# A change to a kernel

A Trainium2 kernel in raw Bass. Each change is traced through the code before it is run; then its result is given, and at the end why.

## The inputs

From the reference program:

~~~python
D_MODEL = 1024
BATCH = 1
SEQ = 1024
DEPTH = 2
DEC_BATCH = 1
DEC_SEQ = 256
PAST_LEN = 128
N_MIXERS = 2
N_CONV_LAYERS = (DEPTH + 1) // 2
N_ATTN_LAYERS = DEPTH // 2
CONV_WIDTH = 31
N_HEADS = 16
HEAD_DIM = D_MODEL // N_HEADS
N_KV_HEADS = 4
GROUP = N_HEADS // N_KV_HEADS
WINDOW = 128
BLOCK = 128
D_FF = 2752
FFN_CONV_WIDTH = 3
LN_EPS = 1e-5
NEG_BIG = -1e30
DEEPNORM_ALPHA = (2.0 * DEPTH) ** 0.25
DEEPNORM_BETA = (8.0 * DEPTH) ** -0.25
kernel_name = "hybrid_conformer_swa_convffn_encoder"
_drawn_inputs = setup_inputs
def setup_inputs(seed: int = 0) -> dict:
    key = jax.random.key(seed)
    ks = jax.random.split(key, 32)
    D, F, KVD = D_MODEL, D_FF, N_KV_HEADS * HEAD_DIM
    nA, nB = N_CONV_LAYERS, N_ATTN_LAYERS
    def nrm(k, shape, scale):
        return jax.random.normal(k, shape, jnp.float32) * scale
    def gain(k, shape):
        return 1.0 + nrm(k, shape, 0.02)
    beta = DEEPNORM_BETA
    w_k = nrm(ks[10], (nB, D, KVD), D ** -0.5)
    w_v = nrm(ks[11], (nB, D, KVD), D ** -0.5 * beta)
    return {
        "x_prompt": nrm(ks[0], (BATCH, SEQ, D), 1.0),
        "x_sample": nrm(ks[1], (DEC_BATCH, DEC_SEQ, D), 1.0),
        "conv_w_pw1": nrm(ks[2], (nA, D, 2 * D), D ** -0.5),
        "conv_b_pw1": nrm(ks[3], (nA, 2 * D), 0.02),
        "conv_w_dw": nrm(ks[4], (nA, CONV_WIDTH, D), CONV_WIDTH ** -0.5),
        "conv_b_dw": nrm(ks[5], (nA, D), 0.02),
        "conv_norm_g": gain(ks[6], (nA, D)),
        "conv_norm_b": nrm(ks[7], (nA, D), 0.02),
        "conv_w_pw2": nrm(ks[8], (nA, D, D), D ** -0.5 * beta),
        "conv_b_pw2": nrm(ks[9], (nA, D), 0.02),
        "attn_w_q": nrm(ks[12], (nB, D, N_HEADS * HEAD_DIM), D ** -0.5),
        "attn_w_kv": jnp.concatenate([w_k, w_v], axis=-1),
        "attn_w_o": nrm(ks[13], (nB, N_HEADS * HEAD_DIM, D), D ** -0.5 * beta),
        "attn_sink": nrm(ks[14], (nB, N_HEADS), 0.5),
        "ffn_w_up": nrm(ks[15], (DEPTH, D, 2 * F), D ** -0.5),
        "ffn_w_dw": nrm(ks[16], (DEPTH, FFN_CONV_WIDTH, 2 * F), FFN_CONV_WIDTH ** -0.5),
        "ffn_b_dw": nrm(ks[17], (DEPTH, 2 * F), 0.02),
        "ffn_w_down": nrm(ks[18], (DEPTH, F, D), F ** -0.5 * beta),
        "ln_mix_g": gain(ks[19], (DEPTH, D)),
        "ln_mix_b": nrm(ks[20], (DEPTH, D), 0.02),
        "ln_ffn_g": gain(ks[21], (DEPTH, D)),
        "ln_ffn_b": nrm(ks[22], (DEPTH, D), 0.02),
    }
def setup_inputs(seed=0):
    import zlib
    import numpy as np
    out = dict(_drawn_inputs(seed))
    spreads = {}
    factors = {'conv_b_pw1': 8.0,
     'conv_b_dw': 6.591,
     'conv_norm_g': 22.647,
     'conv_norm_b': 24.206,
     'conv_b_pw2': 21.607,
     'attn_sink': 8.0,
     'ffn_b_dw': 6.666}
    for name, (base, spread) in spreads.items():
        noise = np.random.default_rng([zlib.crc32(name.encode()), seed]).standard_normal(out[name].shape)
        drawn = base * np.exp(spread * noise) if base else spread * noise
        out[name] = __import__('jax').numpy.asarray(drawn.astype(out[name].dtype))
    for name, factor in factors.items():
        out[name] = (out[name] * factor).astype(out[name].dtype)
    return out
~~~

## The kernel

This version passes the check below. Parts that the changes do not touch are left out, as marked.

~~~python
from contextlib import ExitStack
import concourse.bass as bass
from concourse import mybir
F32 = mybir.dt.float32
F32R = mybir.dt.float32r
I32 = mybir.dt.int32
ALU = mybir.AluOpType
ACT = mybir.ActivationFunctionType
AX_X = mybir.AxisListType.X
P = 128
HALF = 512
RAW = 4
RING = 8
# ... lines 14 to 18 left out
    def one(self):
        self.n += 1
        return 1
    def now(self):
        return self.loop + self.n
    def rounds(self, engine, count, body, per_round):
        body(0, True)
        before = self.n
# ... lines 27 to 31 left out
def trunk(nc, w, out_prompt, out_sample, residual_dram):
    D = w["x_prompt"].shape[2]
    S0, S1 = w["x_prompt"].shape[1], w["x_sample"].shape[1]
    T = S0 + S1
    TT = T // P
    KT = D // P
    T0 = S0 // P
    TAPS = w["conv_w_dw"].shape[1]
    PAD = TAPS // 2
    NKV = 4
    NH = w["attn_sink"].shape[1]
    GROUP = NH // NKV
    HD = D // NH
    KVD = NKV * HD
    F = w["ffn_w_down"].shape[1]
    FT = F // P
    FR = F - FT * P
    DEPTH = w["ffn_w_up"].shape[0]
    NORMS = 2 * DEPTH - 1
    PE_TAPS = 8
    ALPHA = (2.0 * DEPTH) ** 0.25
# ... lines 53 to 55 left out
    CHUNKS = [(0, HALF), (HALF, HALF), (S0, S1)]
    assert S0 == 2 * HALF and S1 <= HALF and FR == 64 and D == 2 * HALF and HD == 64
    GROUPS = (FT - 1) // 2
    assert 2 * GROUPS + 1 == FT and GROUPS % 2 == 0
    CONV_COLS = 2 * FT + 1
# ... lines 61 to 64 left out
    N_FFN = GROUPS * 12 + 10
    B_KV = B_FFN0 + N_FFN
    B_Q = B_KV + 8
# ... lines 68 to 70 left out
    FFN_BASE = [B_FFN0, B_FFN1]
    with ExitStack() as ctx:
        def sb(name, shape, dt=F32, where=ctx):
            return where.enter_context(nc.sbuf_tensor(name, shape, dt))
        def sem(name):
            return ctx.enter_context(nc.semaphore(name))
        XH = sb("x_hi", [P, KT, T], F32R)
# ... lines 78 to 80 left out
        WH = sb("w_hi", [P, RING, HALF], F32R)
        WL = sb("w_lo", [P, RING, HALF], F32R)
# ... lines 83 to 86 left out
        stats = sb("stats", [P, 2, 2, 6])
# ... lines 88 to 109 left out
        with ExitStack() as a:
            gain = sb("gain_rows", [P, D], where=a)
            shift = sb("shift_rows", [P, D], where=a)
            HH = sb("h_hi", [P, 2, T], F32R, where=a)
            HL = sb("h_lo", [P, 2, T], F32R, where=a)
            gu_raw = sb("gate_up_raw", [P, 2, 1 + S0 + 1 + S1 + 1], where=a)
            g_conv = sb("gate_conv", [P, HALF + 1], where=a)
            u_conv = sb("up_conv", [P, HALF + 1], where=a)
        with ExitStack() as a:
            sb("gain_below", [P, D], where=a)
# ... lines 120 to 132 stand in the diff
            srec = sb("one_over_denominator", [P, 3, GROUP], where=a)
        conv = y[:].rearrange("p t d -> p (t d)").rearrange("p (k t) -> p k t", k=KT)
        act_out = y[:, TT - 2:TT, :].rearrange("p b (k t) -> p b k t", t=P)
        q_sb = conv
        bank = [ctx.enter_context(nc.psum_tensor(f"bank{i}", [P, HALF], F32)) for i in range(8)]
        raw_landed = [sem(f"raw_landed{i}") for i in range(RAW)]
        piece_hi = sem("piece_hi")
        piece_split = sem("piece_split")
# ... lines 141 to 148 left out
        vec_step = sem("vec_step")
        act_passed = sem("act_passed")
        turned = sem("tile_turned")
        turned_hi = sem("turned_hi")
        turned_lo = sem("turned_lo")
# ... lines 154 to 169 left out
        std_ready = sem("std_ready")
        conv_var = sem("conv_variances_ready")
# ... lines 172 to 177 stand in the diff
        res_step = sem("residual_step")
        residual_done = sem("residual_done")
        out_stored = sem("out_stored")
        res_stored = sem("residual_stored")
        res_landed = [sem(f"res_landed{i}") for i in range(TT)]
        proj_done = sem("proj_done")
        proj_kept = sem("proj_kept")
        ffn_up = sem("ffn_up_done")
# ... lines 186 to 191 left out
        down_kept = sem("ffn_down_kept")
        qkv_done = sem("qkv_done")
        qkv_kept = sem("qkv_kept")
# ... lines 195 to 211 left out
        residual_rows = [residual_dram[t * P:(t + 1) * P, :] for t in range(TT)]
        def cols(t):
            return slice(t * P, (t + 1) * P)
# ... lines 215 to 302 left out
        N_TABLE_DMAS = 8 * DEPTH + 6 + 2 * NORMS
        V_TAPS = TAPS - PE_TAPS
# ... lines 305 to 312 stand in the diff
        CONV_CHUNKS = [(0, HALF - 1, 0), (HALF - 1, HALF + 1, HALF - 1), (S0, S1, S0 + 1)]
        RAW_COL = [1, 1 + HALF, 1 + S0 + 1]
        def norm_vectors(ln):
            which, layer = ("mix", "ffn")[ln % 2], ln // 2
            return w[f"ln_{which}_g"][layer:layer + 1, :], w[f"ln_{which}_b"][layer:layer + 1, :]
        def ffn_before(layer):
            return 3 * FT_ALL * layer, N_DOWN * layer
        def bank_before(m):
# ... lines 321 to 326 stand in the diff
            pool.memset(ident[:], 0.0).then_inc(pool_step, step.one())
            pool.wait_ge(pool_step, step.now())
# ... lines 329 to 331 left out
            def split(p, landed_value, used_value):
                pool.wait_ge(raw_landed[p % RAW], landed_value)
                if used_value is not None:
                    pool.wait_ge(piece_used, used_value)
                pool.sem_inc(pool_passed, 1)
                pool.tensor_copy(WH[:, p % RING, :], raw[:, p % RAW, :]).then_inc(piece_hi, 1)
# ... lines 338 to 386 left out
        def _(pe):
            owed = [False]
            def product(out, left, right, first, last, uses=0):
                mm = pe.matmul(out, left[0], right[0], start=first, stop=False)
                if owed[0]:
                    mm.then_inc(piece_used, 1)
                pe.matmul(out, left[0], right[1], start=False, stop=False)
                owed[0] = bool(uses)
                return pe.matmul(out, left[1], right[0], start=False, stop=last)
# ... lines 396 to 399 left out
            def wblock(p, k):
                s = (p + k // 4) % RING
                c = slice((k % 4) * P, (k % 4 + 1) * P)
                return WH[:, s, c], WL[:, s, c]
# ... lines 404 to 415 stand in the diff
            for t in range(TT):
                pe.wait_ge(x_landed[t], 16)
                turn_tile(0, t)
            pe.wait_ge(consts_ready, 3)
            pe.wait_ge(tables_landed, 16 * N_TABLE_DMAS)
            for layer in range(DEPTH):
                for tap in range(4):
                    o = (4 * layer + tap) * CONV_COLS
                    mm = pe.transpose(bank[0][:, o:o + CONV_COLS], ffn_rows[:, layer, tap, :],
                                      ident[0:CONV_COLS, 0:CONV_COLS])
            mm.then_inc(tab_turned, 1)
            for k in range(KT):
                mm = pe.transpose(bank[1][:, k * TAPS:(k + 1) * TAPS], conv_rows[:, cols(k)],
                                  ident[0:TAPS, 0:TAPS])
            mm.then_inc(tab_turned, 1)
            n = (5 + 2 * NORMS) * KT
            pe.transpose(bank[2][:, 0:n], chan_rows[:, :], ident[0:n, 0:n]).then_inc(tab_turned, 1)
            def back_tile(t):
                pe.wait_ge(cn_ready, t + 1)
                if t >= 2:
                    pe.wait_ge(silu_ready, t - 1)
                for k in range(KT):
# ... lines 438 to 446 stand in the diff
            def conv_taps(c, i, first):
                pe.wait_ge(diag_ready, i * 2 + c + 1)
                pe.wait_ge(glu_lo_ready, i * 2 + c + 1)
                for ch, (c0, n) in enumerate(CHUNKS):
                    u = 3 * c + ch
                    if not first or u >= 2:
                        pe.wait_ge(acc_ready, i * 6 + u - 1)
                    for j in range(PE_TAPS):
                        at = GLU_COL[ch] - PAD + V_TAPS + j
                        mm = product(bank[6 + u % 2][:, 0:n], (diag[:, 0, j, :], diag[:, 1, j, :]),
# ... lines 457 to 477 left out
            for t in range(TT):
                if t >= 2:
                    pe.wait_ge(ct_kept, t - 1)
                for k in range(KT):
# ... lines 482 to 487 stand in the diff
                            p = base + n * KT + k
                            pe.wait_ge(piece_split, p + 1)
                            for t in range(t0, t1):
# ... lines 491 to 496 stand in the diff
                                if k == KT - 1:
# ... lines 498 to 503 stand in the diff
                back_tile(t)
            pe.wait_ge(silu_lo, BLOCKS[0][1])
            out_projection(B_PW2, 0, lambda k: back_tile(BLOCKS[0][1] + k) if BLOCKS[0][1] + k < TT else None)
# ... lines 507 to 522 stand in the diff
                    if not first or m >= 4:
                        pe.wait_ge(down_kept, d0 + m - 3 + i * 40)
                    for j in range(2):
                        q = p + 2 * n + j
                        r = rows[j]
                        mm = product(bank[4 + m % 4][:, :], (HH[0:r, j, cols(t)], HL[0:r, j, cols(t)]),
                                     (WH[0:r, q % RING, :], WL[0:r, q % RING, :]),
                                     j == 0, j == 1, uses=(t == TT - 1))
                    mm.then_inc(down_done, 1)
# ... lines 532 to 543 left out
                pe.wait_ge(piece_split, p + 6)
                for ch, (c0, n) in enumerate(CHUNKS):
                    pe.wait_ge(ffn_raw, f0 + s + 3 + ch - 1)
                    b = 2 * ((s + 3 + ch) % 2)
                    for k in range(KT):
                        mm = product(bank[b][:, 0:n], wblock(p + 4, k), xpart(k, c0, n),
# ... lines 550 to 601 stand in the diff
                half = slice(par * HD, (par + 1) * HD)
                for r in range(GROUP):
                    u = GROUP * i + r
                    if u >= 3:
                        pe.wait_ge(score_kept, u - 2)
                    pe.matmul(bank[SCORE_BANKS[u % 3]][:, 0:len(kb) * P], q_sb[half, GROUP * rr + r, cols(n)],
                              k_sb[half, rr, kb[0] * P:(kb[-1] + 1) * P], start=True, stop=True
                              ).then_inc(score_done, 1)
            pe.wait_ge(qkv_kept, unit)
            for i in range(3):
                scores(i)
            for i, (n, rr, par) in enumerate(ATT):
# ... lines 614 to 618 left out
                for j in range(len(kb)):
                    for r in range(GROUP):
                        mm = pe.transpose(bank[2 + j][:, cols(r)], probs[:, i % 3, r, cols(j)], ident[:])
                    mm.then_inc(probs_turned, 1)
# ... lines 623 to 627 left out
                for j, b in enumerate(kb):
                    pe.wait_ge(probs_T_kept, KEYS_TO[i] + j + 1)
                    pe.matmul(bank[5 + i % 2][0:HD, :], v_sb[:, b, g * HD:(g + 1) * HD],
                              probsT[:, (KEYS_TO[i] + j) % 2, :], start=(j == 0), stop=(j == len(kb) - 1)
# ... lines 632 to 639 stand in the diff
                body(0, True)
                with act.Fori(1, count) as i:
# ... lines 642 to 644 left out
            for layer in range(DEPTH):
# ... lines 646 to 659 left out
            for ln in range(NORMS):
                for j, vec in enumerate(norm_vectors(ln)):
                    row = 5 + 2 * ln + j
# ... lines 663 to 673 stand in the diff
                    ins = act.activation(rows[:], rows[:], ACT.Copy, scale=ALPHA)
                ins.then_inc(gains_ready, 1)
            def deviation(ln, t):
                act.wait_ge(var_ready, TT * ln + t + 1)
                act.activation(std[:, t:t + 1], mv[:, t, 1:2], ACT.Sqrt, bias=eps[:, 0:1]).then_inc(std_ready, 1)
            def keep_tile(ln, t):
                for half in range(2):
                    act.wait_ge(turned, 2 * (TT * (ln + 1) + t) + half + 1)
# ... lines 682 to 701 stand in the diff
                act.sem_inc(act_passed, 1)
                for part, table in enumerate((tap_hi[:].bitcast(F32), tap_lo[:])):
                    for j in range(PE_TAPS):
                        ins = act.activation(diag[:, part, j, :], ident[:], ACT.Copy,
                                             scale=table[:, bass.ds(i * 2 + c, 1), j])
                ins.then_inc(diag_ready, 1)
# ... lines 708 to 735 left out
            for t in range(TT):
# ... lines 737 to 740 left out
                ins.then_inc(ct_kept, 1)
            act.wait_ge(conv_var, TT)
            act.activation(std[:, :], mv[:, :, 1], ACT.Sqrt, bias=eps[:, 0:1]).then_inc(conv_std, 1)
            for t in range(TT):
# ... lines 745 to 747 left out
                for k in range(KT):
                    ins = act.activation(act_out[:, t % 2, k, :], bank[4 + 2 * (t % 2) + k // 4][:, cols(k % 4)],
                                         ACT.Silu, bias=chan[:, 2, k:k + 1], scale=chan[:, 1, k:k + 1])
# ... lines 751 to 772 stand in the diff
                    if not first or s >= 3:
                        act.wait_ge(ffn_conv, f0 + s - (1 if ch == 0 else 2) + i * 12)
                    for part in range(1 if narrow else 2):
                        ins = act.activation(gu_raw[:, part, col:col + n], bank[2 * (s % 2) + part][:, 0:n],
                                             ACT.Copy)
                    ins.then_inc(ffn_raw, 1)
                    act.wait_ge(ffn_gc, f0 + s + 1 + i * 12)
                    n, rows = CONV_CHUNKS[ch][1], FR if narrow else P
                    act.activation(g_conv[0:rows, 0:n], g_conv[0:rows, 0:n], ACT.Silu).then_inc(ffn_silu, 1)
                def two_groups(i, first):
                    for s in range(12):
                        chunk(i, s, s % 3, first)
                rounds(GROUPS // 2, two_groups)
                if layer + 1 == DEPTH:
                    act.wait_ge(residual_done, TT * use)
# ... lines 788 to 803 stand in the diff
                            act.wait_ge(ln_ready, TT * use + t)
                            act.dma_start(out_rows[t - 1], y[:, t - 1, :]).then_inc(out_stored, 16)
                    act.wait_ge(ln_ready, TT * use + TT)
                    act.dma_start(out_rows[TT - 1], y[:, TT - 1, :]).then_inc(out_stored, 16)
                    act.wait_ge(out_stored, 16 * TT)
            ffn(0, 1)
            unit = 0
# ... lines 811 to 823 stand in the diff
                    keep(q_sb[:, c, c0:c0 + n], n, scale=HD ** -0.5)
            def exponentials(i):
# ... lines 826 to 828 left out
                for r in range(GROUP):
                    act.activation(probs[:, b, r, 0:nk], probs[:, b, r, 0:nk], ACT.Exp,
                                   bias=nmax[:, b, r:r + 1], accum_out=ssum[:, b, r:r + 1])
# ... lines 832 to 834 left out
            for i, (n, rr, par) in enumerate(ATT):
                for j in range(len(key_blocks(n))):
# ... lines 837 to 840 left out
                    act.activation(probsT[:, u % 2, :], bank[2 + j][:, :], ACT.Copy).then_inc(probs_T_kept, 1)
                act.wait_ge(av_done, KEYS_TO[i + 1])
                act.activation(XH[par * HD:(par + 1) * HD, GROUP * rr:GROUP * (rr + 1), cols(n)],
                               bank[5 + i % 2][0:HD, :].rearrange("p (k t) -> p k t", t=P), ACT.Copy
# ... lines 845 to 848 left out
            for t in range(TT):
# ... lines 850 to 859 stand in the diff
            vs = Count()
            def keep_lo(use, t):
                for half in range(2):
# ... lines 863 to 871 stand in the diff
            def norm_stats(ln, t, written):
                dve.wait_ge(*written)
                for half in range(2):
                    dve.bn_stats(stats[:, t % 2, half, :], y[:, t, half * HALF:(half + 1) * HALF]
                                 ).then_inc(vec_step, vs.one())
                dve.wait_ge(vec_step, vs.now())
                dve.bn_aggr(mv[:, t, :], stats[:, t % 2, :, :]).then_inc(var_ready, 1)
            def norm_apply(ln, t, last=False):
                dve.wait_ge(std_ready, TT * ln + t + 1)
                dve.reciprocal(rstd[:, t:t + 1], std[:, t:t + 1]).then_inc(vec_step, vs.one())
                dve.wait_ge(vec_step, vs.now())
                dve.wait_ge(var_ready, TT * ln + t + 1)
                ins = dve.tensor_scalar(y[:, t, :], y[:, t, :], mv[:, t, 0:1], rstd[:, t:t + 1], ALU.subtract,
                                        ALU.mult)
                if last:
                    ins.then_inc(vec_step, vs.one())
                    dve.wait_ge(gains_landed, GAINS_BY[ln])
                    dve.wait_ge(vec_step, vs.now())
                    dve.tensor_tensor(y[:, t, :], y[:, t, :], gain[:], ALU.mult).then_inc(vec_step, vs.one())
                    dve.wait_ge(vec_step, vs.now())
                    ins = dve.tensor_tensor(y[:, t, :], y[:, t, :], shift[:], ALU.add)
                ins.then_inc(ln_ready, 1)
            def residual_tile(r, t):
                dve.wait_ge(gains_ready, r + 1)
                dve.tensor_tensor(y[:, t, :], y[:, t, :], gain[:], ALU.mult).then_inc(res_step, 1)
                dve.wait_ge(res_step, TT * r + t + 1)
                dve.tensor_tensor(y[:, t, :], y[:, t, :], shift[:], ALU.add).then_inc(residual_done, 1)
# ... lines 899 to 976 left out
            def conv_norm(t):
                dve.tensor_scalar(normed[:, t, :], normed[:, t, :], mv[:, t, 0:1], rstd[:, t:t + 1],
                                  ALU.subtract, ALU.mult).then_inc(cn_ready, 1)
# ... lines 980 to 982 left out
            for t in range(TT):
# ... lines 984 to 1021 stand in the diff
                for col in (0, 1 + S0, 1 + S0 + 1 + S1):
                    dve.memset(gu_raw[:, :, col:col + 1], 0.0).then_inc(vec_step, vs.one())
                dve.wait_ge(vec_step, vs.now())
                def conv3(out, part, ch, col, last_sem, rows=P):
                    _, n, a0 = CONV_CHUNKS[ch]
                    tab = lambda tap: ffn_tab[:, layer, tap, col]
                    dve.tensor_scalar(out[:, 0:n], gu_raw[:, part, a0:a0 + n], tab(0), tab(3), ALU.mult,
                                      ALU.add).then_inc(vec_step, vs.one())
# ... lines 1030 to 1055 left out
                def add_down(i, m, t, n):
                    dve.wait_ge(down_done, d0 + m + 1 + i * 40)
                    half = slice(n * HALF, (n + 1) * HALF)
                    dve.tensor_tensor(y[:, t, half], y[:, t, half], bank[4 + m % 4][:], ALU.add
                                      ).then_inc(down_kept, 1)
                def two_groups(i, first):
                    for g in range(2):
                        for f in range(2):
# ... lines 1064 to 1071 stand in the diff
                            for t in range(TT):
                                add_down(i, 20 * g + TT * n + t, t, n)
                vs.rounds(dve, GROUPS // 2, two_groups, 72)
                s = 6 * GROUPS
                for ch in range(3):
                    chunk(0, s + ch, ch, 0, FT - 1, d0 + 20 * GROUPS)
                for ch in range(3):
                    n = CONV_CHUNKS[ch][1]
                    dve.wait_ge(ffn_raw, f0 + s + 3 + ch + 1)
                    conv3(g_conv, 0, ch, slice(2 * FT, 2 * FT + 1), ffn_conv)
                    dve.wait_ge(ffn_conv, f0 + s + 3 + ch + 1)
# ... lines 1083 to 1102 stand in the diff
            dve.scalar_tensor_tensor(out=dist[:], in0=dist[:], scalar=-1.0, in1=dist[:], op0=ALU.mult,
                                     op1=ALU.max).then_inc(vec_step, vs.one())
            dve.wait_ge(vec_step, vs.now())
            def biased_scores(i):
                n, rr, par = ATT[i]
                kb = key_blocks(n)
                nk, d0, b = len(kb) * P, (kb[0] - n + 1) * P, i % 3
# ... lines 1110 to 1142 left out
            def heads_low(i):
# ... lines 1144 to 1146 left out
                dve.tensor_tensor(XL[where], bank[5 + i % 2][0:HD, :].rearrange("p (k t) -> p k t", t=P),
                                  XH[where].bitcast(F32), ALU.subtract).then_inc(av_lo, 1)
# ... lines 1149 to 1151 left out
            for i in range(len(ATT)):
                if i + 1 < len(ATT):
                    normalise(i + 1)
                if i + 3 < len(ATT):
                    biased_scores(i + 3)
# ... lines 1157 to 1163 stand in the diff
        "ffn_w_up", "ffn_w_dw", "ffn_b_dw", "ffn_w_down", "ln_mix_g", "ln_mix_b", "ln_ffn_g", "ln_ffn_b"]
def kernel(**inputs):
# ... lines 1166 to 1184 left out
~~~

## The check

Each version is built for the chip and then run in the instruction-level simulator with its race detector on. The run must end, and the outputs must be finite and agree with the reference within bounds. A version can fail by a data race, a semaphore race, a deadlock, NaN or inf, wrong values, a read of memory that it has not written, or a refusal by the build. The simulator fills memory that was never written with NaN and refuses most reads of bytes that still belong to an earlier tile.

## Change 1, to the kernel above

~~~diff
--- before.py
+++ after.py
@@ -120,13 +120,15 @@
             sb("shift_below", [P, D], where=a)
             pw2_bias = sb("pw2_bias_rows", [P, D], where=a)
         with ExitStack() as a:
-            sb("below", [P, 2 * D + 4 * T], where=a)
-            scaled_tile = sb("gained_tile", [P, 2, KT, P], where=a)
+            sb("below_first", [P, 2 * D + T], where=a)
+            scaled_tile = [sb("gained_tile0", [P, KT, P], where=a)]
+            sb("below_second", [P, 2 * T - D], where=a)
+            scaled_tile.append(sb("gained_tile1", [P, KT, P], where=a))
         with ExitStack() as a:
             k_sb = sb("k", [P, NKV // 2, T], where=a)
-            v_sb = sb("v", [P, TT, KVD], where=a)
             probs = sb("probs", [P, 3, GROUP, 3 * P], where=a)
             probsT = sb("probs_T", [P, 2, GROUP * P], where=a)
+            v_sb = sb("v", [P, TT, KVD], where=a)
             nmax = sb("minus_max", [P, 3, GROUP], where=a)
             sexp = sb("sink_exp", [P, 3, GROUP], where=a)
             ssum = sb("exp_sum", [P, 3, GROUP], where=a)
@@ -172,6 +174,7 @@
         conv_std = sem("conv_deviations_ready")
         var_ready = sem("var_ready")
         gains_landed = sem("gains_landed")
+        bias_landed = sem("bias_landed")
         ln_ready = sem("ln_ready")
         gained = sem("gained")
         gains_ready = sem("gains_ready")
@@ -305,8 +308,9 @@
         FT_ALL = FT + 1
         N_DOWN = 20 * (GROUPS + 1)
         N_PROJ = 2 * TT
-        GAINS_BY = [48, 80, 112, 144]
-        TURN_BANK = [4, 4, 0, 4]
+        GAINS_BY = [32, 64, 96, 128]
+        TURN_BANK = [[4, 6] * (TT // 2), [0, 2, 2, 4, 6] + [4, 6, 4, 6, 4], [0] * TT,
+                     [0, 2, 2, 4, 6] + [4, 6, 4, 6, 4]]
         TILES_TO = [(c0 + n) // P for c0, n in CHUNKS]
         GLU_COL = [PAD, PAD + HALF, PAD + S0 + PAD]
         H_CHUNK = [0 if (t + 1) * P < HALF else 1 if t < T0 else 2 for t in range(TT)]
@@ -321,6 +325,30 @@
             same = [b for b in range(m) if b % TT % 8 == m % TT % 8]
             return same[-1] if same else None
         BLOCKS = [(0, 4), (4, 8), (8, TT)]
+        H_TILE = [min(t * P // HALF, 2) for t in range(TT)]
+        def steps(text):
+            out = []
+            for item in text.split(","):
+                what, j = item.split()
+                out.append((what, tuple(int(v) for v in j.split(".")) if "." in j else int(j)))
+            return out
+        END_ORDER = steps("down 0, down 1, down 2, down 3, down 4, down 5, turn 0, turn 1, turn 2, "
+                          "turn 3, down 6, down 7, k 0.0, turn 4, turn 5, down 8, down 9, k 1.0, turn 6, "
+                          "turn 7, v 0, v 1, turn 8, v 2, v 3, turn 9, k 0.1, k 1.1, v 4, v 5, v 6, v 7, "
+                          "k 0.2, k 1.2, v 8, v 9")
+        END_ORDER_V = steps("add 0, add 1, add 2, add 3, stats 0, stats 1, norm 0, stats 2, norm 1, stats 3, "
+                            "norm 2, add 4, add 5, norm 3, low 0, stats 4, low 1, stats 5, norm 4, low 2, "
+                            "norm 5, low 3, add 6, add 7, stats 6, stats 7, norm 6, low 4, norm 7, low 5, "
+                            "add 8, add 9, stats 8, stats 9, norm 8, low 6, norm 9, low 7, low 8, low 9")
+        END_ORDER_S = steps("dev 0, dev 1, dev 2, dev 3, high 0, high 1, dev 4, high 2, dev 5, high 3, dev 6, "
+                            "dev 7, k 0.0, high 4, high 5, dev 8, dev 9, k 1.0, high 6, high 7, v 0, v 1, "
+                            "high 8, v 2, v 3, high 9, k 0.1, k 1.1, v 4, v 5, v 6, v 7, k 0.2, k 1.2, v 8, v 9")
+        PROJ_ORDER_V = steps("add 0, add 1, add 2, add 3, stats 0, stats 1, norm 0, stats 2, norm 1, stats 3, "
+                             "norm 2, norm 3, add 4, add 5, add 6, add 7, low 0, low 1, stats 4, low 2, "
+                             "stats 5, norm 4, add 8, add 9, low 3, norm 5, stats 6, stats 7, norm 6, norm 7, "
+                             "low 4, stats 8, low 5, stats 9, norm 8, low 6, norm 9, low 7, low 8, low 9")
+        PROJ_ORDER_S = steps("dev 0, dev 1, dev 2, dev 3, high 0, high 1, dev 4, high 2, dev 5, high 3, dev 6, "
+                             "dev 7, high 4, dev 8, high 5, dev 9, high 6, high 7, high 8, high 9")
         @block.gpsimd
         def _(pool):
             step = Count()
@@ -404,12 +432,16 @@
             def xpart(k, c0, n):
                 return XH[:, k, c0:c0 + n], XL[:, k, c0:c0 + n]
             def turn_tile(use, t):
+                before = [s for s in range(t) if TURN_BANK[use][s] == TURN_BANK[use][t]]
+                if use > 0:
+                    pe.wait_ge(ln_ready, TT * (use - 1) + t + 1)
+                    if before:
+                        pe.wait_ge(gained, TT * (use - 1) + before[-1] + 1)
                 for half in range(2):
-                    b = 2 * TT * use + 2 * t + half
-                    if b >= 4:
-                        pe.wait_ge(turned_lo, b - 3)
+                    if use == 0 and before:
+                        pe.wait_ge(turned_lo, 2 * before[-1] + half + 1)
                     for j in range(4):
-                        mm = pe.transpose(bank[TURN_BANK[use] + b % 4][:, cols(j)],
+                        mm = pe.transpose(bank[TURN_BANK[use][t] + half][:, cols(j)],
                                           y[:, t, cols(4 * half + j)], ident[:])
                     mm.then_inc(turned, 1)
             pe.wait_ge(consts_ready, 2)
@@ -438,9 +470,10 @@
                     mm = pe.transpose(bank[4 + 2 * (t % 2) + k // 4][:, cols(k % 4)], normed[:, t, cols(k)],
                                       ident[:])
                 mm.then_inc(cn_turned, 1)
-            def pair_chunk(p, left, right, c0, n, last_chunk):
+            def pair_chunk(p, left, right, c0, n, last_chunk, between={}):
                 for b, q in ((left, p), (right, p + UNIT)):
                     for k in range(KT):
+                        between.get(KT * (q > p) + k, lambda: None)()
                         mm = product(bank[b][:, 0:n], wblock(q, k), xpart(k, c0, n),
                                      k == 0, k == KT - 1, uses=last_chunk and k % 4 == 3)
                 return mm
@@ -482,6 +515,8 @@
                     mm = pe.transpose(bank[2 * (t % 2) + k // 4][:, cols(k % 4)], conv[:, k, cols(t)], ident[:])
                 mm.then_inc(ct_turned, 1)
             def out_projection(base, use, between=None):
+                norm = 2 * use
+                turns = {(4, 4): 0, (4, 6): 1, (8, 0): 2, (8, 4): 3}
                 for n in range(2):
                     for t0, t1 in BLOCKS:
                         for k in range(KT):
@@ -491,6 +526,8 @@
                                 before = bank_before(n * TT + t)
                                 if k == 0 and before is not None:
                                     pe.wait_ge(proj_kept, N_PROJ * use + before + 1)
+                                if k == 0 and n == 1 and t == 8:
+                                    pe.wait_ge(gained, TT * norm + 1)
                                 mm = product(bank[t % 8][:, :], xpart(k, t * P, P),
                                              (WH[:, p % RING, :], WL[:, p % RING, :]),
                                              k == 0, k == KT - 1, uses=(t == TT - 1))
@@ -498,6 +535,10 @@
                                     mm.then_inc(proj_done, 1)
                             if between and n == 0 and t0 == 0:
                                 between(k)
+                            if n == 1 and (t0, k) in turns:
+                                if turns[t0, k] == 3:
+                                    pe.wait_ge(proj_kept, N_PROJ * use + TT + 6)
+                                turn_tile(norm + 1, turns[t0, k])
                         if between and n == 0 and t0 == 0:
                             pe.wait_ge(silu_lo, TT)
             for t in range(BLOCKS[0][1]):
@@ -507,16 +548,24 @@
             def ffn(layer, use):
                 base = FFN_BASE[layer]
                 f0, d0 = ffn_before(layer)
+                later = [{2: 4, 8: 5, 14: 6}, {2: 8, 4: 9}]
+                def turns_between(s):
+                    return {step: (lambda t=t: turn_tile(use, t)) for step, t in later[s].items()}
                 def up_tile(p, i, s0, first):
                     for ch, (c0, n) in enumerate(CHUNKS):
                         s = s0 + ch
+                        if first and s == 0:
+                            pe.wait_ge(proj_kept, N_PROJ * (layer + 1))
+                        if first and s == 1:
+                            turn_tile(use, 7)
                         if first and s < 3:
                             pe.wait_ge(turned_lo, 2 * (TT * use + TILES_TO[ch]))
                         if ch == 0:
                             pe.wait_ge(piece_split, i * 24 + p + 4)
                         if not first or s >= 2:
                             pe.wait_ge(ffn_raw, f0 + s - 1 + i * 12)
-                        pair_chunk(p, 2 * (s % 2), 2 * (s % 2) + 1, c0, n, ch == 2).then_inc(ffn_up, 1)
+                        pair_chunk(p, 2 * (s % 2), 2 * (s % 2) + 1, c0, n, ch == 2,
+                                   turns_between(s) if first and s < 2 else {}).then_inc(ffn_up, 1)
                 def down_bank(p, i, m, t, n, h0, rows, first):
                     if n == 0:
                         pe.wait_ge(ffn_h, f0 + h0 + H_CHUNK[t] + 1 + i * 12)
@@ -550,52 +599,52 @@
                                      k == 0, k == KT - 1, uses=(ch == 2 and k % 4 == 3))
                     mm.then_inc(ffn_up, 1)
                 pe.wait_ge(piece_split, p + 10)
-                for t in range(TT):
+                def last_down(t):
                     for n in range(2):
                         down_bank(p + 6, 0, 20 * GROUPS + 2 * t + n, t, n, s + 3, (P, FR), False)
-                    if layer + 1 < DEPTH and t >= 2:
-                        pe.wait_ge(ln_ready, TT * use + t - 1)
-                        turn_tile(use + 1, t - 2)
-                if layer + 1 < DEPTH:
-                    for t in range(TT - 2, TT):
-                        pe.wait_ge(ln_ready, TT * use + t + 1)
-                        turn_tile(use + 1, t)
-            def turn_after_projection(use):
-                for t in range(TT):
-                    pe.wait_ge(ln_ready, TT * (use - 1) + t + 1)
-                    if t == 0:
-                        pe.wait_ge(proj_kept, N_PROJ * (1 if use == 1 else 2))
-                    turn_tile(use, t)
-            turn_after_projection(1)
-            ffn(0, 1)
-            pe.wait_ge(turned_lo, 2 * TT * 3)
+                return last_down
             unit = 0
             def take_bank():
-                if unit >= 4:
-                    pe.wait_ge(qkv_kept, unit - 3)
-            def channel_projection(p):
                 nonlocal unit
+                if unit >= 2:
+                    pe.wait_ge(qkv_kept, unit - 1)
+                unit += 1
+                return bank[2 + (unit - 1) % 2]
+            def channel_projection(p, ch):
+                c0, n = CHUNKS[ch]
+                out = take_bank()
                 pe.wait_ge(piece_split, p + 2)
-                for ch, (c0, n) in enumerate(CHUNKS):
-                    take_bank()
-                    for k in range(KT):
-                        mm = product(bank[unit % 4][:, 0:n], wblock(p, k), xpart(k, c0, n),
-                                     k == 0, k == KT - 1, uses=(ch == 2 and k % 4 == 3))
-                    mm.then_inc(qkv_done, 1)
-                    unit += 1
-            for c in range(2):
-                channel_projection(B_KV + 2 * c)
-            pe.wait_ge(piece_split, B_KV + 8)
-            for t in range(TT):
-                take_bank()
+                for k in range(KT):
+                    mm = product(out[:, 0:n], wblock(p, k), xpart(k, c0, n),
+                                 k == 0, k == KT - 1, uses=(ch == 2 and k % 4 == 3))
+                mm.then_inc(qkv_done, 1)
+            def v_projection(t):
+                out = take_bank()
+                pe.wait_ge(piece_split, B_KV + 8)
                 for k in range(KT):
                     q, c = (B_KV + 4 + k // 2) % RING, slice((k % 2) * KVD, (k % 2 + 1) * KVD)
-                    mm = product(bank[unit % 4][:, 0:KVD], xpart(k, t * P, P), (WH[:, q, c], WL[:, q, c]),
+                    mm = product(out[:, 0:KVD], xpart(k, t * P, P), (WH[:, q, c], WL[:, q, c]),
                                  k == 0, k == KT - 1, uses=(t == TT - 1 and k % 2 == 1))
                 mm.then_inc(qkv_done, 1)
-                unit += 1
+            last_down = ffn(0, 1)
+            split_to = 0
+            for what, j in END_ORDER:
+                if what == "down":
+                    last_down(j)
+                elif what == "turn":
+                    turn_tile(2, j)
+                else:
+                    ch = j[1] if what == "k" else H_TILE[j]
+                    if ch >= split_to:
+                        pe.wait_ge(turned_lo, 2 * (TT * 2 + TILES_TO[ch]))
+                        split_to = ch + 1
+                    if what == "k":
+                        channel_projection(B_KV + 2 * j[0], ch)
+                    else:
+                        v_projection(j)
             for c in range(KT):
-                channel_projection(B_Q + 2 * c)
+                for ch in range(3):
+                    channel_projection(B_Q + 2 * c, ch)
             def scores(i):
                 n, rr, par = ATT[i]
                 kb = key_blocks(n)
@@ -632,8 +681,9 @@
                               ).then_inc(av_done, 1)
             pe.wait_ge(av_lo, len(ATT))
             out_projection(B_O, 1)
-            turn_after_projection(3)
-            ffn(1, 3)
+            last_down = ffn(1, 3)
+            for t in range(TT):
+                last_down(t)
         @block.scalar
         def _(act):
             def rounds(count, body):
@@ -663,11 +713,9 @@
                     act.dma_start(chan_rows[row * KT:(row + 1) * KT, :],
                                   vec.rearrange("a (k p) -> (a k) p", p=P)).then_inc(tables_landed, 16)
             act.dma_start(sink[:], w["attn_sink"][0:1, :].to_broadcast([P, NH])).then_inc(tables_landed, 16)
-            def load_gains(ln, bias=None):
+            def load_gains(ln):
                 for rows, vec in zip((gain, shift), norm_vectors(ln)):
                     act.dma_start(rows[:], vec.to_broadcast([P, D])).then_inc(gains_landed, 16)
-                if bias is not None:
-                    act.dma_start(pw2_bias[:], bias.to_broadcast([P, D])).then_inc(gains_landed, 16)
             def scale_gains(ln):
                 act.wait_ge(gains_landed, GAINS_BY[ln])
                 for rows in (gain, shift):
@@ -682,20 +730,23 @@
                     if half == 0 and t >= 2:
                         act.wait_ge(turned_lo, 2 * (TT * (ln + 1) + t - 1))
                     for k in range(4 * half, 4 * half + 4):
-                        ins = act.activation(scaled_tile[:, t % 2, k, :],
-                                             bank[TURN_BANK[ln + 1] + 2 * (t % 2) + half][:, cols(k % 4)],
+                        ins = act.activation(scaled_tile[t % 2][:, k, :],
+                                             bank[TURN_BANK[ln + 1][t] + half][:, cols(k % 4)],
                                              ACT.Identity, scale=chan[:, 5 + 2 * ln, k:k + 1],
                                              bias=chan[:, 6 + 2 * ln, k:k + 1])
                 ins.then_inc(gained, 1)
                 act.wait_ge(gained, TT * ln + t + 1)
                 for half in range(2):
                     k = slice(4 * half, 4 * half + 4)
-                    act.activation(XH[:, k, cols(t)], scaled_tile[:, t % 2, k, :], ACT.Copy).then_inc(turned_hi, 1)
+                    act.activation(XH[:, k, cols(t)], scaled_tile[t % 2][:, k, :], ACT.Copy).then_inc(turned_hi, 1)
+            def norm_after_projection(ln):
+                for what, t in PROJ_ORDER_S:
+                    {"dev": deviation, "high": keep_tile}[what](ln, t)
             for b in range(2 * TT):
                 t, half = b // 2, b % 2
                 act.wait_ge(turned, b + 1)
                 act.activation(XH[:, 4 * half:4 * half + 4, cols(t)],
-                               bank[TURN_BANK[0] + b % 4][:].rearrange("p (k t) -> p k t", t=P), ACT.Copy
+                               bank[TURN_BANK[0][t] + half][:].rearrange("p (k t) -> p k t", t=P), ACT.Copy
                                ).then_inc(turned_hi, 1)
             act.wait_ge(tab_kept, 5)
             def diagonals(c, i):
@@ -751,22 +802,16 @@
                 ins.then_inc(silu_ready, 1)
                 act.wait_ge(silu_ready, t + 1)
                 act.activation(XH[:, :, cols(t)], act_out[:, t % 2, :, :], ACT.Copy).then_inc(silu_hi, 1)
+            act.dma_start(pw2_bias[:], w["conv_b_pw2"][0:1, :].to_broadcast([P, D])).then_inc(bias_landed, 16)
             for t in range(TT):
                 if t == TT - 2:
                     act.wait_ge(silu_lo, TT)
                 act.dma_start(y[:, t, :], x_rows[t]).then_inc(res_landed[t], 16)
-            load_gains(0, w["conv_b_pw2"][0:1, :])
-            for t in range(TT):
-                deviation(0, t)
-            for t in range(TT):
-                keep_tile(0, t)
+            load_gains(0)
+            scale_gains(0)
+            norm_after_projection(0)
             def ffn(layer, use):
                 f0, _ = ffn_before(layer)
-                if layer > 0:
-                    act.wait_ge(residual_done, TT * (use - 1))
-                    load_gains(use - 1)
-                scale_gains(use - 1)
-                act.wait_ge(turned_lo, 2 * TT * (use + 1))
                 def chunk(i, s, ch, first, narrow=False):
                     n, col = CHUNKS[ch][1], RAW_COL[ch]
                     act.wait_ge(ffn_up, f0 + s + 1 + i * 12)
@@ -788,16 +833,7 @@
                     load_gains(use)
                 for s in range(6 * GROUPS, 6 * GROUPS + 6):
                     chunk(0, s, s % 3, False, narrow=s >= 6 * GROUPS + 3)
-                if layer + 1 < DEPTH:
-                    for t in range(TT):
-                        deviation(use, t)
-                        if t >= 2:
-                            keep_tile(use, t - 2)
-                    for t in range(TT - 2, TT):
-                        keep_tile(use, t)
-                    for t in range(TT):
-                        act.dma_start(residual_rows[t], y[:, t, :]).then_inc(res_stored, 16)
-                else:
+                if layer + 1 == DEPTH:
                     for t in range(TT):
                         deviation(use, t)
                         if t >= 1:
@@ -811,13 +847,19 @@
             def keep(out, n, scale=1.0):
                 nonlocal unit
                 act.wait_ge(qkv_done, unit + 1)
-                act.activation(out, bank[unit % 4][:, 0:n], ACT.Copy, scale=scale).then_inc(qkv_kept, 1)
+                act.activation(out, bank[2 + unit % 2][:, 0:n], ACT.Copy, scale=scale).then_inc(qkv_kept, 1)
                 unit += 1
-            for c in range(2):
-                for c0, n in CHUNKS:
-                    keep(k_sb[:, c, c0:c0 + n], n)
-            for t in range(TT):
-                keep(v_sb[:, t, :], KVD)
+            for what, j in END_ORDER_S:
+                if what == "dev":
+                    deviation(1, j)
+                elif what == "high":
+                    keep_tile(1, j)
+                    act.dma_start(residual_rows[j], y[:, j, :]).then_inc(res_stored, 16)
+                elif what == "k":
+                    c0, n = CHUNKS[j[1]]
+                    keep(k_sb[:, j[0], c0:c0 + n], n)
+                else:
+                    keep(v_sb[:, j, :], KVD)
             act.wait_ge(res_stored, 16 * TT)
             for c in range(KT):
                 for c0, n in CHUNKS:
@@ -850,10 +892,10 @@
                 act.dma_start(y[:, t, :], residual_rows[t]).then_inc(res_landed[t], 16)
             load_gains(1)
             scale_gains(1)
-            for t in range(TT):
-                deviation(2, t)
-            for t in range(TT):
-                keep_tile(2, t)
+            act.wait_ge(residual_done, 2 * TT)
+            load_gains(2)
+            scale_gains(2)
+            norm_after_projection(2)
             ffn(1, 3)
         @block.vector
         def _(dve):
@@ -863,9 +905,9 @@
                     b = 2 * TT * use + 2 * t + half
                     k = slice(4 * half, 4 * half + 4)
                     if use == 0:
-                        whole = bank[TURN_BANK[0] + b % 4][:].rearrange("p (k t) -> p k t", t=P)
+                        whole = bank[TURN_BANK[0][t] + half][:].rearrange("p (k t) -> p k t", t=P)
                     else:
-                        whole = scaled_tile[:, t % 2, k, :]
+                        whole = scaled_tile[t % 2][:, k, :]
                     dve.wait_ge(turned_hi, b + 1)
                     dve.tensor_tensor(XL[:, k, cols(t)], whole, XH[:, k, cols(t)].bitcast(F32), ALU.subtract
                                       ).then_inc(turned_lo, 1)
@@ -984,38 +1026,33 @@
                 if t + AHEAD < TT:
                     conv_norm(t + AHEAD)
                 silu_low(t)
-            def out_projection(use, ln, biased):
-                for n in range(2):
-                    for t in range(TT):
-                        m = n * TT + t
-                        if n == 0:
-                            dve.wait_ge(res_landed[t], 16 * (use + 1))
-                            if use:
-                                residual_tile(1, t)
-                                dve.wait_ge(residual_done, TT + t + 1)
-                        dve.wait_ge(proj_done, N_PROJ * use + m + 1)
-                        half = slice(n * HALF, (n + 1) * HALF)
-                        if use:
-                            ins = dve.tensor_tensor(y[:, t, half], y[:, t, half], bank[t % 8][:], ALU.add)
-                        else:
-                            ins = dve.scalar_tensor_tensor(out=y[:, t, half], in0=y[:, t, half], scalar=ALPHA,
-                                                           in1=bank[t % 8][:], op0=ALU.mult, op1=ALU.add)
-                        ins.then_inc(proj_kept, 1)
-                        if n == 0:
-                            continue
-                        written = (proj_kept, N_PROJ * use + m + 1)
-                        if biased:
-                            dve.wait_ge(gains_landed, GAINS_BY[ln])
-                            dve.wait_ge(*written)
-                            dve.tensor_tensor(y[:, t, :], y[:, t, :], pw2_bias[:], ALU.add
-                                              ).then_inc(vec_step, vs.one())
-                            written = (vec_step, vs.now())
-                        norm_stats(ln, t, written)
-                        if t >= 1:
-                            norm_apply(ln, t - 1)
-                norm_apply(ln, TT - 1)
+            def out_projection(use, ln):
+                def add(n, t):
+                    m, half = n * TT + t, slice(n * HALF, (n + 1) * HALF)
+                    dve.wait_ge(proj_done, N_PROJ * use + m + 1)
+                    dve.tensor_tensor(y[:, t, half], y[:, t, half], bank[t % 8][:], ALU.add
+                                      ).then_inc(proj_kept, 1)
                 for t in range(TT):
-                    keep_lo(ln + 1, t)
+                    dve.wait_ge(res_landed[t], 16 * (use + 1))
+                    if use:
+                        residual_tile(1, t)
+                        dve.wait_ge(residual_done, TT + t + 1)
+                    else:
+                        dve.wait_ge(bias_landed, 16)
+                        dve.scalar_tensor_tensor(out=y[:, t, :], in0=y[:, t, :], scalar=ALPHA,
+                                                 in1=pw2_bias[:], op0=ALU.mult, op1=ALU.add
+                                                 ).then_inc(vec_step, vs.one())
+                        dve.wait_ge(vec_step, vs.now())
+                    add(0, t)
+                for what, t in PROJ_ORDER_V:
+                    if what == "add":
+                        add(1, t)
+                    elif what == "stats":
+                        norm_stats(ln, t, (proj_kept, N_PROJ * use + TT + t + 1))
+                    elif what == "norm":
+                        norm_apply(ln, t)
+                    else:
+                        keep_lo(ln + 1, t)
             def ffn(layer, use):
                 f0, d0 = ffn_before(layer)
                 dve.wait_ge(turned_lo, 2 * TT * (use + 1))
@@ -1064,8 +1101,8 @@
                             for ch in range(3):
                                 done = None if first and g == 0 else d0 + 20 * g + i * 40
                                 chunk(i, 6 * g + 3 * f + ch, ch, f, 2 * g + f, done)
-                                if first and g == 0 and 3 * f + ch < TT // 2:
-                                    for t in (2 * (3 * f + ch), 2 * (3 * f + ch) + 1):
+                                if first and g == 0 and 3 * f + ch > 0:
+                                    for t in (2 * (3 * f + ch) - 2, 2 * (3 * f + ch) - 1):
                                         residual_tile(use - 1, t)
                                         dve.wait_ge(residual_done, TT * (use - 1) + t + 1)
                         for n in range(2):
@@ -1083,20 +1120,27 @@
                     dve.tensor_copy(u_conv[0:FR, 0:n], g_conv[FR:P, 0:n]).then_inc(ffn_gc, 1)
                     dve.wait_ge(ffn_gc, f0 + s + 3 + ch + 1)
                     split_hidden(0, s + 3 + ch, ch, 1, FR)
-                turning = layer + 1 < DEPTH
-                for t in range(TT):
+                def last_add(t):
                     for n in range(2):
                         add_down(0, 20 * GROUPS + 2 * t + n, t, n)
-                    norm_stats(use, t, (down_kept, d0 + 20 * GROUPS + 2 * t + 2))
-                    if t >= 1:
-                        norm_apply(use, t - 1, last=not turning)
-                    if turning and t >= 3:
-                        keep_lo(use + 1, t - 3)
-                norm_apply(use, TT - 1, last=not turning)
-                for t in range(TT - 3, TT):
-                    if turning:
-                        keep_lo(use + 1, t)
-            out_projection(0, 0, True)
+                if layer + 1 < DEPTH:
+                    for what, t in END_ORDER_V:
+                        if what == "add":
+                            last_add(t)
+                        elif what == "stats":
+                            norm_stats(use, t, (down_kept, d0 + 20 * GROUPS + 2 * t + 2))
+                        elif what == "norm":
+                            norm_apply(use, t)
+                        else:
+                            keep_lo(use + 1, t)
+                else:
+                    for t in range(TT):
+                        last_add(t)
+                        norm_stats(use, t, (down_kept, d0 + 20 * GROUPS + 2 * t + 2))
+                        if t >= 1:
+                            norm_apply(use, t - 1, last=True)
+                    norm_apply(use, TT - 1, last=True)
+            out_projection(0, 0)
             ffn(0, 1)
             dve.wait_ge(tables_landed, 16 * N_TABLE_DMAS)
             dve.wait_ge(consts_ready, 3)
@@ -1157,7 +1201,7 @@
                 if i >= 1:
                     heads_low(i - 1)
             heads_low(len(ATT) - 1)
-            out_projection(1, 2, False)
+            out_projection(1, 2)
             ffn(1, 3)
 _INS = ["x_prompt", "x_sample", "conv_w_pw1", "conv_b_pw1", "conv_w_dw", "conv_b_dw", "conv_norm_g",
         "conv_norm_b", "conv_w_pw2", "conv_b_pw2", "attn_w_q", "attn_w_kv", "attn_w_o", "attn_sink",
~~~

### Trace

1. Hunks in order.
- 120: splits `scaled_tile` into two tensors between fillers `below_first` and `below_second`; moves `v_sb` after `probsT`.
- 172: new semaphore `bias_landed`.
- 305: `GAINS_BY` becomes 32/64/96/128; `TURN_BANK` becomes per tile.
- 321: order lists for PE, DVE and ACT.
- 404: `turn_tile` waits on `ln_ready` and `gained`.
- 438, 482–498: `pair_chunk(between)`; turns inside `out_projection`.
- 507–550: turns in the first `up_tile`; `last_down`; qkv units on banks 2 and 3; `END_ORDER` interleaves.
- 632, 663–751: PE tail, `load_gains`, `keep_tile`, bias load.
- 788–850: ACT end order, stores, k/v copies.
- 863–1157: DVE `keep_lo`, projection, residual timing, end order.

2. Layout, in fp32 words per partition from the common base of the scopes, with D = 1024 and T = 1280. `gain` is 0–1024, `shift` 1024–2048, `HH` 2048–4608 (j=0 2048–3328, j=1 3328–4608), `HL` 4608–7168 (j=0 4608–5888, j=1 5888–7168), `gu_raw` 7168–9734, with `g_conv` and `u_conv` after it. The old filler of 2D+4T = 7168 put both scaled tiles in `gu_raw`. Now `below_first` is 2048+1280 = 3328, so `scaled_tile[0]` is 3328–4352, which is `HH[:, 1, 0:1024]`. `below_second` is 2560−1024 = 1536, so `scaled_tile[1]` is 5888–6912, which is `HL[:, 1, 0:1024]`. `k_sb` is 0–2560, `probs` 2560–7168, `probsT` 7168–8192, `v_sb` 8192–10752. The top of the scope does not grow.

3. Does the earlier bias load hit live bytes? `pw2_bias` is 2048–3072. The load follows the ACT loop over all silu tiles, and each tile's Silu reads a transposed bank, so all `normed` tiles have been turned by then. The row `dve.wait_ge(bias_landed, 16)` covers the first read. `GAINS_BY` counts two DMAs per load, 32 each: loads 0, 1, 2 and the last give 32, 64, 96, 128, in agreement.

4. Turns in the first projection (use 1, banks `[0, 2, 2, 4, 6, 4, 6, 4, 6, 4]`). Turn 0 writes banks 0 and 1 while tiles 4–7 use banks 4–7. It waits for `ln_ready` 1, and the DVE runs `add 0` to `add 3` before `norm 0`, so banks 0–3 have been drained. Tile 8 returns to bank 0 after `pe.wait_ge(gained, TT * norm + 1)`. Turn 2 reuses bank 2 after `gained` for tile 1. Turn 3 writes banks 4 and 5 after `proj_kept` reaches TT+6, meaning tiles 4 and 5. In `up_tile`, s=0 waits for all 20 `proj_kept` before banks 0–3 and the later turns on 4–7. Turn 7 (bank 4) waits for `gained` of tile 5, and turns 8 and 9 for tiles 6 and 7. This part closes.

5. Can those waits cycle? s=0 needs `turned_lo` for tiles 0–3; `low 3` follows `add 9` on the DVE, and all projection products precede s=0 on PE. `high 3` needs `dev 5`, whose `stats 5` precedes `low 3`. s=1 issues turn 7 before waiting for tiles 0–7, and `high 7` needs only deviations. s=2 has turns 8 and 9 behind it. No cycle. The scaled tiles occupy j=1 of `HH` and `HL` here too, but `dve.wait_ge(turned_lo, 2 * TT * (use + 1))` precedes any new hidden write, so layer 0 begins cleanly.

6. Now the end of layer 0, where the hidden buffers are still live. `last_down` calls `down_bank(..., (P, FR), False)`, which reads `HH[0:r, j, cols(t)], HL[0:r, j, cols(t)]` for j = 0 with 128 rows and j = 1 with 64 rows. For t=6 the j=1 read is `HH[0:64, 1, 768:896]` and the same columns of `HL`; for t=7 it is 896:1024. These lie inside `scaled_tile[0][:, 6..7, :]` and `scaled_tile[1][:, 6..7, :]`. Tiles 8 and 9 start at column 1024, past the scaled tiles.

7. When does ACT write the scaled tiles? PE order is `down 5, turn 0, turn 1, turn 2, turn 3, down 6, down 7`. ACT order is `dev 0` to `dev 3`, `high 0, high 1, dev 4, high 2, dev 5, high 3`. `keep_tile(1, 0)` waits only for `turned` of turn 0 and then writes all eight k of `scaled_tile[0]`. Nothing there refers to down 6.

8. Is the overlap ordered? `TURN_BANK[2]` is all 0, so turn 1 waits for `gained` ≥ 11, the end of high 0's writes. Turn 2 waits for high 1 and turn 3 for high 2. Thus high 0, 1 and 2 finish writing before down 6 on every schedule. Down 6 then multiplies normalised activations in place of the hidden values for features 0–63 of the last partial tile. That alone gives wrong sums for token tiles 6 and 7.

9. High 3 is different. It writes `scaled_tile[1]`, i.e. `HL[:, 1, 0:1024]`. Its waits are: `turned` ≥ 2·23+1 and +2, met by turn 3, which PE issues before down 6; `turned_lo` ≥ 2·(20+2) = 44, met by `low 1`; and, ahead of it on ACT, `var_ready` from `stats 5`, which needs down 5 only. None counts down 6 or 7.

10. In the other direction, down 6 (m = 212) waits `down_kept` ≥ d0+209, met by `add 4`, and `ffn_h`, met long before. Turn 3 before it waited for `gained` of tile 2, not 3. So the PE reads of `HL[0:64, 1, 768:1024]` in down 6 and 7 and the ACT writes of `scaled_tile[1][:, 6:8, :]` by high 3 have no ordering either way. The Trainium skill's architecture page says engines run in parallel and synchronise only through semaphores, and calls unsynced access to the same memory a real hazard.

11. Could the partial tile live in j=0 instead? `split_hidden(0, s + 3 + ch, ch, 1, FR)` names index 1 and `rows[j]` gives FR to j=1, so the bytes are needed. Partitions 0–63 are common, since the scaled tile covers all 128.

12. Remaining places. `k 0.0` writes words 0–512, in `gain`, after the layer-0 residual use. `k 1.1` and `k 1.2` reach `HH` j=0, but come after down 9 on PE. `v_sb` overlies `gu_raw` and the conv buffers, whose last reads come in or before the hidden writes that feed the last downs; v comes later. Banks 2 and 3 alternate under `qkv_kept`, unit−1, and the ACT copy uses `2 + unit % 2`, matching. The `high` stores read `y` after `norm`; `res_stored` is awaited before q overwrites it.

13. Ranking. The first layer and projection appear sound. At the end of layer 0, down 6 and 7 read hidden bytes already replaced (certain wrong values at the output), while high 3 writes the `HL` half beside those same reads with no wait on either side. The unordered access is present in every schedule and is met mid-run, before outputs are compared. The forecast is a data race.

Verdict before the run: it fails with a data race (chance of passing: 4 in 100).

### Result

The version read memory that it had not written, or went out of bounds.

~~~text
RuntimeError: Attempt to read data for sbuf tensor h_hi (id: 37) accessed memory that's potentially conflicting with
  - gained_tile0 (line 74, 
~~~

## Trying a fix

Steps 6 to 8 found this: down 6 and down 7 read h_hi j=1, columns 768 to 1023, after high 0 filled gained_tile0. Moving both downs ahead of turn 0 orders those reads before every tile write, including step 9's high 3. The message is cut.

~~~diff
--- before.py
+++ after.py
@@ -333,6 +333,6 @@
                 out.append((what, tuple(int(v) for v in j.split(".")) if "." in j else int(j)))
             return out
-        END_ORDER = steps("down 0, down 1, down 2, down 3, down 4, down 5, turn 0, turn 1, turn 2, "
-                          "turn 3, down 6, down 7, k 0.0, turn 4, turn 5, down 8, down 9, k 1.0, turn 6, "
+        END_ORDER = steps("down 0, down 1, down 2, down 3, down 4, down 5, down 6, down 7, turn 0, turn 1, "
+                          "turn 2, turn 3, k 0.0, turn 4, turn 5, down 8, down 9, k 1.0, turn 6, "
                           "turn 7, v 0, v 1, turn 8, v 2, v 3, turn 9, k 0.1, k 1.1, v 4, v 5, v 6, v 7, "
                           "k 0.2, k 1.2, v 8, v 9")
~~~

Downs 8 and 9 read from column 1024, past both scaled tiles. Downs 6 and 7 need only add 4 and add 5, which the vector order reaches before low 0, so no turn is awaited in a cycle. Their four banks stay full until add 6 and add 7, and every turned and qkv count is unchanged. The remaining risk is a second fault hidden in left-out lines or in the bias and projection changes. Chance of passing: 87 in 100.

The patched version passed the check.

The run confirms that with `down 6` and `down 7` ahead of `turn 0` the refused read is gone; the patched version was not run on a chip. The layout stays as the change made it. The price is an overlap: turns 0 to 2 now also wait behind `add 5`; turn 3 did so before, since its `ln_ready` wait needs `norm 3`, which follows `add 5` in the vector order. The forecast's "need only add 4 and add 5" leaves out the `ffn_h` wait in `down_bank`, met earlier.

## Why change 1 failed

The deciding rule is the check's own: it refuses most reads of bytes that now hold another tensor's data, and it refused this one. Before the change the filler `2 * D + 4 * T` put both scaled tiles at word 7168, in `gu_raw`, clear of the hidden values, so turning tiles between the last downs was harmless.

A chip would be harmed: those hidden values are physically replaced before the product, giving wrong sums (not run).

The trace in hindsight. Steps 6 to 8 found the overlap and proved the overwrite certain. Step 8 then called the result "wrong sums", and step 13 forecast a data race from `high 3`. The check as printed "refuses most reads of bytes that still belong to an earlier tile", and a matmul's read of `HH` after `gained_tile0` was written there is met as such a refusal before outputs are compared.

The printed `product` settles the order too. For j = 1 its first matmul takes `left[0]`, the `HH` part; `left[1]`, the `HL` part, comes third. `HL` was also already overwritten by `high 1`, since turn 2 waits for `gained` ≥ 12; steps 9 and 13 did not use that.

The `high 3` race in steps 9 and 10 follows from the printed waits, though the message does not show it. The patched version lacks it: `high 3` waits for turn 3, which PE now issues after `down 7`.

Step 5 errs in a detail that does not bear on the result: `high 7` needs more than deviations, since `keep_tile` also waits for `turned` and, through `turned_lo` ≥ 32, for `low 5`.

To carry over. When tensors in separate scopes share addresses and a change interleaves phases, list each reader still to come after the overlay is written. If waits order that write before a read of the old tensor, and the read is among the most that the simulator refuses, as this matmul's is, forecast the refused read ahead of wrong values, and ahead of any race that is not met earlier in the run.
